# A change to a kernel

A Trainium2 kernel in Tile. Each change is traced through the code before it is run; then its result is given, and at the end why.

## The inputs

From the reference program:

~~~python
D_MODEL = 2048
BATCH = 1
SEQ = 256
DEPTH = 1
HEAD_DIM = 128
RET_HEADS = 8
GDN_HEADS = 8
RET_WIDTH = RET_HEADS * HEAD_DIM
GDN_WIDTH = GDN_HEADS * HEAD_DIM
MIX_WIDTH = RET_WIDTH + GDN_WIDTH
D_FF = 5632
CHUNK = 64
CONV_K = 4
ROPE_THETA = 10000.0
EPS = 1e-6
N_IN = 4 * RET_WIDTH + 4 * GDN_WIDTH + 2 * GDN_HEADS
kernel_name = "hybrid_retention_gdn_macaron"
_drawn_inputs = setup_inputs
def setup_inputs(seed: int = 0) -> dict:
    key = jax.random.key(seed)
    ks = jax.random.split(key, 20)
    f32 = jnp.float32
    def nrm(k, shape, fan_in):
        return jax.random.normal(k, shape, f32) * fan_in ** -0.5
    def gain(k, shape):
        return 1.0 + 0.02 * jax.random.normal(k, shape, f32)
    x = jax.random.normal(ks[0], (BATCH, SEQ, D_MODEL), f32)
    positions = jnp.broadcast_to(jnp.arange(SEQ, dtype=jnp.int32), (BATCH, SEQ))
    dt = jnp.exp(jax.random.uniform(ks[10], (DEPTH, GDN_HEADS), f32, np.log(1e-3), np.log(1e-1)))
    return {
        "x": x,
        "positions": positions,
        "norm_ffn1_w": gain(ks[1], (DEPTH, D_MODEL)),
        "ffn1_w_gate": nrm(ks[2], (DEPTH, D_MODEL, D_FF), D_MODEL),
        "ffn1_w_up": nrm(ks[3], (DEPTH, D_MODEL, D_FF), D_MODEL),
        "ffn1_w_down": nrm(ks[4], (DEPTH, D_FF, D_MODEL), D_FF),
        "norm_mix_w": gain(ks[5], (DEPTH, D_MODEL)),
        "w_in": nrm(ks[6], (DEPTH, D_MODEL, N_IN), D_MODEL),
        "conv_w": nrm(ks[7], (DEPTH, CONV_K, 3 * GDN_WIDTH), CONV_K),
        "gdn_a_log": jnp.log(jax.random.uniform(ks[8], (DEPTH, GDN_HEADS), f32, 1.0, 16.0)),
        "gdn_dt_bias": dt + jnp.log(-jnp.expm1(-dt)),
        "gdn_norm_w": gain(ks[9], (DEPTH, HEAD_DIM)),
        "w_out": nrm(ks[11], (DEPTH, MIX_WIDTH, D_MODEL), MIX_WIDTH),
        "norm_ffn2_w": gain(ks[12], (DEPTH, D_MODEL)),
        "ffn2_w_gate": nrm(ks[13], (DEPTH, D_MODEL, D_FF), D_MODEL),
        "ffn2_w_up": nrm(ks[14], (DEPTH, D_MODEL, D_FF), D_MODEL),
        "ffn2_w_down": nrm(ks[15], (DEPTH, D_FF, D_MODEL), D_FF),
        "norm_final_w": gain(ks[16], (D_MODEL,)),
    }
def setup_inputs(seed=0):
    import zlib
    import numpy as np
    out = dict(_drawn_inputs(seed))
    spreads = {}
    factors = {'norm_ffn1_w': 5.081,
     'norm_mix_w': 2.872,
     'gdn_norm_w': 19.204,
     'norm_ffn2_w': 25.845,
     'norm_final_w': 24.518}
    for name, (base, spread) in spreads.items():
        noise = np.random.default_rng([zlib.crc32(name.encode()), seed]).standard_normal(out[name].shape)
        drawn = base * np.exp(spread * noise) if base else spread * noise
        out[name] = __import__('jax').numpy.asarray(drawn.astype(out[name].dtype))
    for name, factor in factors.items():
        out[name] = (out[name] * factor).astype(out[name].dtype)
    return out
~~~

## The kernel

This version passes the check below. Parts that the changes do not touch are left out, as marked.

~~~python
# ... lines 1 to 5 stand in the diff
from concourse import mybir
from concourse._compat import with_exitstack
F32 = mybir.dt.float32
F32R = mybir.dt.float32r
AF = mybir.ActivationFunctionType
ALU = mybir.AluOpType
PSUM = bass.MemoryType.PSUM
P = 128
T = 256
NT = T // P
D = 2048
KD = D // P
FF = 5632
NB = 512
HD = 128
NH = 8
EPS = 1e-6
NLEV = 7
HALF = P // 2
LEV0 = 4
B0 = 1 << LEV0
RET_W = NH * HD
O_RQ, O_RK, O_RV, O_RG = 0, RET_W, 2 * RET_W, 3 * RET_W
O_GQ, O_GK, O_GV, O_GZ = (4 * RET_W + i * RET_W for i in range(4))
O_AB = 8 * RET_W
N_IN = 8 * RET_W + 2 * NH
C_ID = 0
C_U = C_ID + P
C_SL = C_U + P
# ... lines 35 to 37 left out
C_LEV = C_EYE + B0
C_INVF = C_LEV + (NLEV - LEV0) * HALF
C_DEC = C_INVF + 64
# ... lines 41 to 51 left out
    same = r // B0 == s // B0
# ... lines 53 to 56 left out
        left = i % (2 << k) < 1 << k
# ... lines 58 to 64 left out
        dec = np.where(rel >= 0, np.exp(lg * np.maximum(rel, 0)), 0.0) * HD ** -0.5
# ... lines 66 to 68 left out
def hybrid_layer(ctx: ExitStack, tc: tile.TileContext, a: dict, out: bass.AP):
    nc = tc.nc
    V, S, G, PE = nc.vector, nc.scalar, nc.gpsimd, nc.tensor
    const = ctx.enter_context(tc.tile_pool(name="const", bufs=1))
    keep = ctx.enter_context(tc.tile_pool(name="keep", bufs=1))
    small = ctx.enter_context(tc.tile_pool(name="small", bufs=2))
    wraw = ctx.enter_context(tc.tile_pool(name="wraw", bufs=4))
    wsp = ctx.enter_context(tc.tile_pool(name="wsp", bufs=3))
    acc = ctx.enter_context(tc.tile_pool(name="acc", bufs=4, space=PSUM))
    mx = ctx.enter_context(tc.tile_pool(name="mx", bufs=4, space=PSUM))
    x = keep.tile([P, NT, D], F32, name="x")
    xv = a["x"][0].rearrange("(t p) d -> p t d", p=P)
    ident = const.tile([P, P], F32, name="ident")
# ... lines 82 to 88 left out
    def weight_piece(src, k, n):
        raw = wraw.tile([P, k, n], F32, name="raw")
        nc.sync.dma_start(raw, src)
        hi = wsp.tile([P, k, n], F32R, name="whi")
        S.copy(hi, raw)
        lo = wsp.tile([P, k, n], F32R, name="wlo")
        V.tensor_tensor(lo, raw, hi.bitcast(F32), ALU.subtract)
        return hi, lo
# ... lines 97 to 132 stand in the diff
        return xh[:, k, :], xl[:, k, :]
    def transposed_split(hi, lo, k0, src, n):
        for i in range(0, n, 2):
            pt = mx.tile([P, 2, T], F32, name="mx")
            for j in range(2):
                for t in range(NT):
                    PE.transpose(pt[:, j, t * P:(t + 1) * P], src[:, t, (i + j) * P:(i + j + 1) * P], ident)
            split(hi[:, k0 + i:k0 + i + 2, :], lo[:, k0 + i:k0 + i + 2, :], pt)
# ... lines 141 to 144 left out
    def norm_block(ssq, i, b):
        kb = NB // P
        for k in range(b * kb, (b + 1) * kb, 2):
            pt = mx.tile([P, 2, T], F32, name="mx")
            for j in range(2):
                for t in range(NT):
                    PE.transpose(pt[:, j, t * P:(t + 1) * P], x[:, t, (k + j) * P:(k + j + 1) * P], ident)
            for j in range(2):
                w = nwt[:, i, k + j:k + j + 1]
                hi, lo = xh[:, k + j, :], xl[:, k + j, :]
                S.mul(hi, pt[:, j, :], w)
                V.scalar_tensor_tensor(lo, pt[:, j, :], w, hi.bitcast(F32), ALU.mult, ALU.subtract)
        square_sum(ssq, b)
# ... lines 158 to 162 left out
    def power(dst, src, e, w):
        G.tensor_tensor(dst, src, cexp[e][:, 0:1].broadcast_to([P, w]), ALU.pow)
    def row_factor(ssq):
        r = small.tile([P, NT], F32, name="rms")
        V.tensor_reduce(r, ssq, mybir.AxisListType.X, ALU.add)
        V.tensor_scalar(r, r, 1.0 / D, EPS, ALU.mult, ALU.add)
        q = small.tile([P, NT], F32, name="rfac")
        power(q, r, -0.5, NT)
        return q
    def ffn(idx, factor, after, lead=None):
        wg, wu, wd = a[f"ffn{idx}_w_gate"][0], a[f"ffn{idx}_w_up"][0], a[f"ffn{idx}_w_down"][0]
        nblk = FF // NB
        halves = [range(0, (nblk + 1) // 2), range((nblk + 1) // 2, nblk)]
        kb = NB // P
        rf = None
        with tc.tile_pool(name=f"ffn{idx}", bufs=1) as hp, tc.tile_pool(name=f"ffe{idx}", bufs=2) as ep:
            hh = hp.tile([P, len(halves[0]) * kb, T], F32R, name="hh")
            hl = hp.tile([P, len(halves[0]) * kb, T], F32R, name="hl")
            for hf in halves:
                rows = [(k, k) for k in range(KD)]
# ... lines 183 to 195 stand in the diff
                        rf = factor()
                    sg = ep.tile([P, NT, NB], F32, name="sg")
                    for t in range(NT):
                        S.activation(sg[:, t, :], g[t], AF.Silu, scale=rf[:, t:t + 1])
                    u = u or product(x_left, wu, rows, b * NB)
                    h = ep.tile([P, NT, NB], F32, name="h")
# ... lines 202 to 204 left out
                r0 = hf[0] * kb
                rows = [(k, r0 + k) for k in range(len(hf) * kb)]
                for b in range(D // NB):
                    o = product(lambda k: (hh[:, k, :], hl[:, k, :]), wd, rows, b * NB)
                    for t in range(NT):
                        xs = x[:, t, b * NB:(b + 1) * NB]
                        V.scalar_tensor_tensor(xs, o[t], 0.5, xs, ALU.mult, ALU.add)
                    if hf is halves[1]:
                        after(b)
    ssq1, ssq2, ssq3, ssq4 = (small.tile([P, NT, D // NB], F32, name=f"ssq{i}", bufs=1) for i in range(4))
    def start(b):
# ... lines 216 to 244 stand in the diff
        def last(b):
            square_sum(ssq4, b)
            for t in range(NT):
                xs = x[:, t, b * NB:(b + 1) * NB]
                V.tensor_tensor(xs, xs, nw[:, b * NB:(b + 1) * NB], ALU.mult)
        ffn(2, lambda: row_factor(ssq3), last)
        rf = row_factor(ssq4)
        ov = out[0].rearrange("(t p) d -> p t d", p=P)
        for b in range(2):
            cs = slice(b * D // 2, (b + 1) * D // 2)
            V.tensor_scalar_mul(x[:, 0, cs], x[:, 0, cs], rf[:, 0:1])
# ... lines 256 to 266 stand in the diff
    NG = NH // GH
    GW = GH * HD
    with ExitStack() as ctx:
        mk = ctx.enter_context(tc.tile_pool(name="mk", bufs=1))
        sm = ctx.enter_context(tc.tile_pool(name="sm", bufs=1))
        pb = ctx.enter_context(tc.tile_pool(name="pb", bufs=2))
        rt = ctx.enter_context(tc.tile_pool(name="rt", bufs=1))
        cst = mk.tile([P, C_DEC - P], F32, name="cst")
        nc.scalar.dma_start(cst, a["cst"][:, P:C_DEC])
        def C(o, n=P):
            return cst[:, o - P:o - P + n]
        U, SL = C(C_U), C(C_SL)
        alog = mk.tile([P, NH], F32, name="alog")
        nc.scalar.dma_start(alog, a["gdn_a_log"][0].partition_broadcast(P))
        dtb = mk.tile([P, NH], F32, name="dtb")
        nc.scalar.dma_start(dtb, a["gdn_dt_bias"][0].partition_broadcast(P))
        gnw = mk.tile([P, HD], F32, name="gnw")
        nc.scalar.dma_start(gnw, a["gdn_norm_w"][0].partition_broadcast(P))
        cw = mk.tile([P, 24, 4], F32, name="cw")
# ... lines 286 to 387 stand in the diff
                for j in range(2):
                    for t in range(NT):
                        PE.transpose(pt[:, j, t * P:(t + 1) * P], src[:, t, (i + j) * P:(i + j + 1) * P], ident)
                for j in range(2):
                    w = cw[:, ct0 + i + j, :]
                    yy = y[:, i + j, :]
                    S.mul(yy, pt[:, j, :], w[:, 3:4])
# ... lines 395 to 404 stand in the diff
                PE.transpose(pt[:, j, :], src[:, j, c * P:(c + 1) * P], ident)
            return pt
        def square_sums(pt, dst):
            junk = sm.tile([P, P], F32, name="junk")
            for j in range(GH):
                S.activation(junk, pt[:, j, :], AF.Square, accum_out=dst[:, j:j + 1])
        def four(f):
            pt = mx.tile([P, GH, P], F32, name="mx")
            for j in range(GH):
                lhsT, rhs = f(j)
                PE.matmul(pt[:, j, :], lhsT=lhsT, rhs=rhs, start=True, stop=True)
# ... lines 416 to 436 stand in the diff
            power(nk, ss[:, 0, :], 0.5, NT * GH)
            ck = sm.tile([P, NT, GH], F32, name="ck")
            V.reciprocal(ck, ss[:, 0, :].rearrange("p (a b) -> p a b", a=NT))
# ... lines 440 to 449 stand in the diff
                              start=True, stop=True)
                for c in range(NT):
                    V.scalar_tensor_tensor(Nt[:, j, c, :], pt[:, c, 0, :], ck[:, c, j:j + 1], dec[:, hs + j, c, :],
                                           ALU.mult, ALU.mult)
                V.tensor_tensor(At[:, j], pt[:, :, 1, :], dec[:, hs + j], ALU.mult)
            X = gd.tile([P, GH * NT, P], F32, name="X")
            Y = gd.tile([P, GH * NT, P], F32, name="Y")
            Ntf = Nt.rearrange("p h c t -> p (h c) t")
            quads = [slice(q, q + 4) for q in range(0, GH * NT, 4)]
            def quad(n, f):
                pt = mx.tile([P, 4, n], F32, name="mx")
                for i in range(4):
                    lhsT, rhs = f(i)
                    PE.matmul(pt[:, i, :], lhsT=lhsT, rhs=rhs, start=True, stop=True)
                return pt
            def transpose_quad(src):
                pt = mx.tile([P, 4, P], F32, name="mx")
                for i in range(4):
                    PE.transpose(pt[:, i, :], src[:, i, :], ident)
# ... lines 469 to 503 stand in the diff
                            PE.matmul(d[:HALF, i, :], lhsT=Pm[:, i, :], rhs=Y[:, sl.start + i, HALF:], start=True, stop=True)
                        V.tensor_tensor(Yr, Yr, d[:HALF], ALU.subtract)
            Yv = Y.rearrange("p (h c) t -> p h c t", c=NT)
            w = gd.tile([P, NT, GH, P], F32, name="w", tag="X")
# ... lines 508 to 521 stand in the diff
            G.tensor_tensor(sq, of, of, ALU.mult)
            so = sm.tile([P, NT * GH], F32, name="so")
            V.tensor_reduce(so, sq, mybir.AxisListType.X, ALU.add)
            V.tensor_scalar(so, so, 1.0 / HD, None, ALU.mult)
# ... lines 526 to 554 stand in the diff
            for t in range(NT):
                cb = cosT[:, t, :].unsqueeze(1).unsqueeze(1).broadcast_to([P, GH, 2, 64])
                sb = sinT[:, t, :].unsqueeze(1).broadcast_to([P, GH, 64])
                G.tensor_tensor(t2[:, t, :, 0, :], sv[:, t, :, 1, :], sb, ALU.mult)
                G.tensor_tensor(t2[:, t, :, 1, :], sv[:, t, :, 0, :], sb, ALU.mult)
# ... lines 560 to 565 stand in the diff
                for j in range(2):
# ... lines 567 to 582 stand in the diff
                PE.matmul(pt[:, T:T + P], lhsT=kT[:, j, P:], rhs=qT[:, j, P:], start=True, stop=True)
# ... lines 584 to 590 stand in the diff
                PE.matmul(op[0][:, j, :], lhsT=scs[j][:, 0:P], rhs=v[:, 0, vj], start=True, stop=True)
            for j in range(GH):
                vj = slice(j * HD, (j + 1) * HD)
                PE.matmul(op[1][:, j, :], lhsT=scs[j][:, P:T], rhs=v[:, 0, vj], start=True, stop=False)
                PE.matmul(op[1][:, j, :], lhsT=scs[j][:, T:], rhs=v[:, 1, vj], start=False, stop=True)
            mv = sm.tile([P, NT * GH, 2], F32, name="mv")
            for t in range(NT):
                for j in range(GH):
                    bs = sm.tile([P, 6], F32, name="bs", bufs=4)
                    V.bn_stats(bs, op[t][:, j, :])
                    V.bn_aggr(mv[:, t * GH + j, :], bs)
            ve = sm.tile([P, NT * GH], F32, name="ve")
            V.tensor_scalar(ve, mv[:, :, 1], EPS, None, ALU.add)
            rs = sm.tile([P, NT * GH], F32, name="rs")
            power(rs, ve, -0.5, NT * GH)
            o = rt.tile([P, NT, GH, P], F32, name="rd")
            for t in range(NT):
                for j in range(GH):
# ... lines 609 to 631 stand in the diff
def kernel(**inputs):
    import concourse.bacc as _bacc
    from concourse.bass_utils import run_bass_kernel_spmd as _run
    nc = _bacc.Bacc("TRN2", target_bir_lowering=False, num_devices=1)
    host = {n: np.ascontiguousarray(inputs[n]) for n in _INS}
    norms = [host.pop(n)[0] for n in ("norm_ffn1_w", "norm_mix_w", "norm_ffn2_w")]
# ... lines 638 to 640 left out
    arrays, args = {}, {}
    for name, v in host.items():
        arrays[f"in_{name}_dram"] = v
        args[name] = nc.dram_tensor(f"in_{name}_dram", v.shape, mybir.dt.from_np(v.dtype), kind="ExternalInput").ap()
# ... lines 645 to 649 left out
~~~

## The check

Each version is built for the chip and then run in the instruction-level simulator with its race detector on. The run must end, and the outputs must be finite and agree with the reference within bounds. A version can fail by a data race, a semaphore race, a deadlock, NaN or inf, wrong values, a read of memory that it has not written, or a refusal by the build. The simulator fills memory that was never written with NaN and refuses most reads of bytes that still belong to an earlier tile. Tile gives a tile its slot at its first write; tiles of one tag take their slots in the order in which the code first writes them, while other ready work may be reordered; a deadlock over slots is found when the kernel is built.

## Change 1, to the kernel above

~~~diff
--- before.py
+++ after.py
@@ -1,5 +1,7 @@
 import math
+from collections import deque
 from contextlib import ExitStack
+from itertools import islice
 import numpy as np
 import concourse.bass as bass
 import concourse.tile as tile
@@ -97,36 +99,36 @@
     def split(hi, lo, src):
         S.copy(hi, src)
         V.tensor_tensor(lo, src, hi.bitcast(F32), ALU.subtract)
-    def product_steps(left, w, rows, c0):
+    def product_units(left, w, rows, c0):
         accs = [acc.tile([P, NB], F32, name="acc") for _ in range(NT)]
         n = len(rows)
-        kp = 2
-        def step(k0):
-            grp = rows[k0:k0 + kp]
-            r0 = grp[0][1]
-            src = w[r0 * P:(r0 + len(grp)) * P, c0:c0 + NB].rearrange("(k p) f -> p k f", p=P)
-            hi, lo = weight_piece(src, len(grp), NB)
-            for j, (kl, _) in enumerate(grp):
-                first, last = k0 + j == 0, k0 + j == n - 1
-                lh, ll = left(kl)
-                for t in range(NT):
-                    o = accs[t]
-                    sh = lh[:, t * P:(t + 1) * P]
-                    sl = ll[:, t * P:(t + 1) * P]
-                    PE.matmul(o, lhsT=sh, rhs=hi[:, j, :], start=first, stop=False)
-                    PE.matmul(o, lhsT=sh, rhs=lo[:, j, :], start=False, stop=False)
-                    PE.matmul(o, lhsT=sl, rhs=hi[:, j, :], start=False, stop=last)
-        return accs, [lambda k0=k0: step(k0) for k0 in range(0, n, kp)]
+        def units():
+            for k0 in range(0, n, 2):
+                grp = rows[k0:k0 + 2]
+                r0 = grp[0][1]
+                src = w[r0 * P:(r0 + len(grp)) * P, c0:c0 + NB].rearrange("(k p) f -> p k f", p=P)
+                hi, lo = weight_piece(src, len(grp), NB)
+                for j, (kl, _) in enumerate(grp):
+                    first, last = k0 + j == 0, k0 + j == n - 1
+                    lh, ll = left(kl)
+                    for t in range(NT):
+                        o = accs[t]
+                        sh = lh[:, t * P:(t + 1) * P]
+                        sl = ll[:, t * P:(t + 1) * P]
+                        PE.matmul(o, lhsT=sh, rhs=hi[:, j, :], start=first, stop=False)
+                        PE.matmul(o, lhsT=sh, rhs=lo[:, j, :], start=False, stop=False)
+                        PE.matmul(o, lhsT=sl, rhs=hi[:, j, :], start=False, stop=last)
+                        yield
+        return accs, units()
     later = []
     def do_later():
         for f in later:
             f()
         later.clear()
     def product(*args):
-        accs, steps = product_steps(*args)
-        for i, step in enumerate(steps):
-            step()
-            if i == 0:
+        accs, units = product_units(*args)
+        for i, _ in enumerate(units):
+            if i == 2 * NT - 1:
                 do_later()
         return accs
     def x_left(k):
@@ -183,13 +185,12 @@
                 for i, b in enumerate(hf):
                     u = None
                     if b == 0 and lead:
-                        g, gs = product_steps(x_left, wg, rows, 0)
-                        u, us = product_steps(x_left, wu, rows, 0)
-                        n = len(gs) * NB // D
+                        g, gs = product_units(x_left, wg, rows, 0)
+                        u, us = product_units(x_left, wu, rows, 0)
                         for xb in range(D // NB):
                             lead(xb)
-                            for step in gs[xb * n:(xb + 1) * n] + us[xb * n:(xb + 1) * n]:
-                                step()
+                            for units in (gs, us):
+                                deque(islice(units, NT * kb), 0)
                     else:
                         g = product(x_left, wg, rows, b * NB)
                     if rf is None:
@@ -216,29 +217,16 @@
         load_x(b)
         norm_block(ssq1, 0, b)
     ffn(1, lambda: row_factor(ssq1), lambda b: later.append(lambda: norm_block(ssq2, 1, b)), start)
-    do_later()
     with tc.tile_pool(name="gd", bufs=1) as gd:
-        env = dict(x_left=x_left, ident=ident, mx=mx, product=product, power=power,
-                   transposed_split=transposed_split, weight_piece=weight_piece)
-        mixed = mixer(tc, a, row_factor(ssq2), gd, env)
-        rows = [(4 * i + j, r0 + j) for i, (r0, _, _) in enumerate(mixed) for j in range(4)]
-        def m_left(k):
-            return tuple(p[:, k % 4, :] for p in mixed[k // 4][1:])
-        for b0 in range(0, D // NB, 2):
-            pair = [product_steps(m_left, a["w_out"][0], rows, b * NB) for b in (b0, b0 + 1)]
-            n = len(pair[0][1]) * 3 // 4
-            for part in (slice(0, n), slice(n, None)):
-                for b, (o, steps) in zip((b0, b0 + 1), pair):
-                    for step in steps[part]:
-                        step()
-                    if part.stop is None:
-                        for t in range(NT):
-                            xs = x[:, t, b * NB:(b + 1) * NB]
-                            V.tensor_tensor(xs, o[t], xs, ALU.add)
-                        later.append(lambda b=b: norm_block(ssq3, 2, b))
-                    elif b0:
-                        do_later()
-    do_later()
+        def mixed_out(o, b):
+            for t in range(NT):
+                xs = x[:, t, b * NB:(b + 1) * NB]
+                V.tensor_tensor(xs, o[t], xs, ALU.add)
+            later.append(lambda: norm_block(ssq3, 2, b))
+        env = dict(x_left=x_left, ident=ident, mx=mx, product=product, product_units=product_units, power=power,
+                   transposed_split=transposed_split, weight_piece=weight_piece, do_later=do_later, mixed_out=mixed_out,
+                   row_factor=lambda: row_factor(ssq2))
+        mixer(tc, a, gd, env)
     with tc.tile_pool(name="nrm2", bufs=1) as nrm:
         nw = nrm.tile([P, D], F32, name="normw")
         nc.scalar.dma_start(nw, a["norm_final_w"].partition_broadcast(P))
@@ -256,11 +244,11 @@
             S.mul(x[:, 1, cs], x[:, 1, cs], rf[:, 1:2])
             nc.sync.dma_start(ov[:, 0, cs], x[:, 0, cs])
             nc.scalar.dma_start(ov[:, 1, cs], x[:, 1, cs])
-def mixer(tc, a, rf, gd, env):
+def mixer(tc, a, gd, env):
     nc = tc.nc
     V, S, G, PE = nc.vector, nc.scalar, nc.gpsimd, nc.tensor
-    x_left, ident, mx, product, power, transposed_split, weight_piece = (
-        env[k] for k in ("x_left", "ident", "mx", "product", "power", "transposed_split", "weight_piece"))
+    x_left, ident, mx, power, transposed_split = (env[k] for k in ("x_left", "ident", "mx", "power", "transposed_split"))
+    product, product_units, weight_piece = (env[k] for k in ("product", "product_units", "weight_piece"))
     w_in = a["w_in"][0]
     rows = [(k, k) for k in range(KD)]
     GH = 4
@@ -286,102 +274,129 @@
         nc.scalar.dma_start(cw, a["conv_w"])
         ones = mk.tile([P, 1], F32, name="ones")
         V.memset(ones, 1.0)
+        chains = deque()
+        def run(units):
+            wait = 0
+            for _ in units:
+                wait -= 1
+                while wait <= 0 and chains:
+                    n = next(chains[0], None)
+                    if n is None:
+                        chains.popleft()
+                    else:
+                        wait = n
+        def finish_chains():
+            while chains:
+                deque(chains.popleft(), 0)
+        rf, gs = [], {}
+        def evacuated(col, dst=None, func=AF.Copy):
+            ps, units = product_units(x_left, w_in, rows, col)
+            run(units)
+            if dst is None:
+                dst = pb.tile([P, NT, NB], F32, name="pe")
+            for t in range(NT):
+                S.activation(dst[:, t, :], ps[t], func, scale=rf[0][:, t:t + 1])
+            return dst
+        rowsel = mk.tile([P, B0 - 1, P], F32, name="rowsel")
         cosT = mk.tile([P, NT, 64], F32, name="cosT")
         sinT = mk.tile([P, NT, 64], F32, name="sinT")
-        posi = sm.tile([P, NT], mybir.dt.int32, name="posi")
-        nc.scalar.dma_start(posi, a["positions"][0].rearrange("(t p) -> p t", p=P))
-        posf = sm.tile([P, NT], F32, name="posf")
-        V.tensor_copy(posf, posi)
-        ang = sm.tile([P, NT, 64], F32, name="ang")
-        for t in range(NT):
-            V.tensor_scalar_mul(ang[:, t, :], C(C_INVF, 64), posf[:, t:t + 1])
-        full = 2.0 * math.pi
-        parts, rest = [], full
-        for _ in range(5):
-            f, e = math.frexp(rest)
-            parts.append(math.ldexp(math.floor(f * 2 ** 11), e - 11))
-            rest -= parts[-1]
-        magic = 1.5 * 2 ** 23
-        turns = sm.tile([P, NT, 64], F32, name="turns")
-        th = sm.tile([P, NT, 64], F32R, name="th")
-        tl = sm.tile([P, NT, 64], F32, name="tl")
-        for _ in range(2):
-            V.tensor_scalar(turns, ang, 1.0 / full, None, ALU.mult)
-            V.tensor_scalar(turns, turns, magic, magic, ALU.add, ALU.subtract)
-            V.tensor_copy(th, turns)
-            V.tensor_tensor(tl, turns, th.bitcast(F32), ALU.subtract)
-            for part in parts:
-                for tx in (th.bitcast(F32), tl):
-                    V.scalar_tensor_tensor(ang, tx, -part, ang, ALU.mult, ALU.add)
-        V.tensor_scalar(ang, ang, -math.pi, math.pi, ALU.max, ALU.min)
-        S.activation(sinT, ang, AF.Sin)
-        V.scalar_tensor_tensor(ang, ang, -1.0, ang, ALU.mult, ALU.min)
-        V.tensor_scalar(ang, ang, math.pi / 2, None, ALU.add)
-        S.activation(cosT, ang, AF.Sin)
-        rowsel = mk.tile([P, B0 - 1, P], F32, name="rowsel")
-        for j in range(B0 - 1):
-            src = ident.rearrange("p (n r) -> p n r", r=B0)[:, :, j:j + 1].broadcast_to([P, P // B0, B0])
-            G.tensor_copy(rowsel[:, j, :].rearrange("p (n r) -> p n r", r=B0), src)
-        src = w_in[:, O_AB:O_AB + 2 * NH].rearrange("(k p) f -> p k f", p=P)
-        hi, lo = weight_piece(src, KD, 2 * NH)
-        abt = mx.tile([P, 512], F32, name="mx")
-        for k in range(KD):
-            xhk, xlk = x_left(k)
-            for i, (lhsT, rhs) in enumerate(((hi, xhk), (lo, xhk), (hi, xlk))):
-                PE.matmul(abt[:2 * NH, :T], lhsT=lhsT[:, k, :], rhs=rhs, start=k + i == 0, stop=k == KD - 1 and i == 2)
-        abc = sm.tile([2 * NH, T], F32, name="abc")
-        S.copy(abc, abt[:2 * NH, :T])
-        ab = mx.tile([P, NT, 2 * NH], F32, name="mx")
-        sab = sm.tile([P, NT, 2 * NH], F32, name="sab")
-        for t in range(NT):
-            PE.transpose(ab[:, t, :], abc[:, t * P:(t + 1) * P], ident[:2 * NH, :2 * NH])
-            S.mul(sab[:, t, :], ab[:, t, :], rf[:, t:t + 1])
-        z = sm.tile([P, NT, NH], F32, name="z")
-        for t in range(NT):
-            V.tensor_tensor(z[:, t, :], sab[:, t, :NH], dtb, ALU.add)
-        az = sm.tile([P, NT, NH], F32, name="az")
-        V.scalar_tensor_tensor(az, z, -1.0, z, ALU.mult, ALU.min)
-        S.activation(az, az, AF.Exp)
-        eb = sm.tile([P, NT, NH], F32, name="eb")
-        S.activation(eb, sab[:, :, NH:], AF.Exp, scale=-1.0)
-        ea = sm.tile([P, NH], F32, name="ea")
-        S.activation(ea, alog, AF.Exp)
-        S.activation(az, az, AF.Ln, bias=ones)
-        V.scalar_tensor_tensor(z, z, 0.0, az, ALU.max, ALU.add)
         g = mk.tile([P, NT, NH], F32, name="g")
-        for t in range(NT):
-            V.scalar_tensor_tensor(g[:, t, :], z[:, t, :], -1.0, ea, ALU.mult, ALU.mult)
         beta = mk.tile([P, NT, NH], F32, name="beta")
-        V.tensor_scalar(eb, eb, 1.0, None, ALU.add)
-        V.reciprocal(beta, eb)
-        gp = mx.tile([P, 512], F32, name="mx")
-        for c in range(NT):
-            PE.matmul(gp[:, c * NH:(c + 1) * NH], lhsT=U, rhs=g[:, c, :], start=True, stop=True)
-        PE.matmul(gp[:, NT * NH:(NT + 1) * NH], lhsT=SL, rhs=g[:, 0, :], start=True, stop=True)
         eg = mk.tile([P, NT + 1, NH], F32, name="eg")
-        S.activation(eg.rearrange("p a b -> p (a b)"), gp[:, :(NT + 1) * NH], AF.Exp)
         kdl = eg[:, NT, :]
         dec = mk.tile([P, NH, NT, P], F32, name="dec")
-        for h0 in range(0, NH, 2):
-            dp = mx.tile([P, 4, P], F32, name="mx")
-            gu = pb.tile([P, 4, P], F32, name="pe")
-            for i in range(4):
-                h, c = h0 + i // 2, i % 2
-                V.tensor_scalar_mul(gu[:, i, :], U, g[:, c, h:h + 1])
-            PE.matmul(dp, lhsT=SL, rhs=gu, start=True, stop=True)
-            dv = dec[:, h0:h0 + 2].rearrange("p h c t -> p (h c) t")
-            S.activation(dv, dp, AF.Exp)
-            G.tensor_tensor(dv, dv, U.unsqueeze(1).broadcast_to([P, 4, P]), ALU.mult)
-        def evacuated(col, dst=None, func=AF.Copy):
-            ps = product(x_left, w_in, rows, col)
-            if dst is None:
-                dst = pb.tile([P, NT, NB], F32, name="pe")
-            for t in range(NT):
-                S.activation(dst[:, t, :], ps[t], func, scale=rf[:, t:t + 1])
-            return dst
+        def gates_chain():
+            env["do_later"]()
+            rf.append(env["row_factor"]())
+            yield 8
+            src = w_in[:, O_AB:O_AB + 2 * NH].rearrange("(k p) f -> p k f", p=P)
+            hi, lo = weight_piece(src, KD, 2 * NH)
+            abt = mx.tile([P, 512], F32, name="mx")
+            for k in range(KD):
+                xhk, xlk = x_left(k)
+                for i, (lhsT, rhs) in enumerate(((hi, xhk), (lo, xhk), (hi, xlk))):
+                    PE.matmul(abt[:2 * NH, :T], lhsT=lhsT[:, k, :], rhs=rhs, start=k + i == 0, stop=k == KD - 1 and i == 2)
+            abc = sm.tile([2 * NH, T], F32, name="abc")
+            S.copy(abc, abt[:2 * NH, :T])
+            yield 2
+            ab = mx.tile([P, NT, 2 * NH], F32, name="mx")
+            sab = sm.tile([P, NT, 2 * NH], F32, name="sab")
+            for t in range(NT):
+                PE.transpose(ab[:, t, :], abc[:, t * P:(t + 1) * P], ident[:2 * NH, :2 * NH])
+                S.mul(sab[:, t, :], ab[:, t, :], rf[0][:, t:t + 1])
+            yield 1
+            z = sm.tile([P, NT, NH], F32, name="z")
+            for t in range(NT):
+                V.tensor_tensor(z[:, t, :], sab[:, t, :NH], dtb, ALU.add)
+            az = sm.tile([P, NT, NH], F32, name="az")
+            V.scalar_tensor_tensor(az, z, -1.0, z, ALU.mult, ALU.min)
+            S.activation(az, az, AF.Exp)
+            eb = sm.tile([P, NT, NH], F32, name="eb")
+            S.activation(eb, sab[:, :, NH:], AF.Exp, scale=-1.0)
+            ea = sm.tile([P, NH], F32, name="ea")
+            S.activation(ea, alog, AF.Exp)
+            S.activation(az, az, AF.Ln, bias=ones)
+            V.scalar_tensor_tensor(z, z, 0.0, az, ALU.max, ALU.add)
+            for t in range(NT):
+                V.scalar_tensor_tensor(g[:, t, :], z[:, t, :], -1.0, ea, ALU.mult, ALU.mult)
+            V.tensor_scalar(eb, eb, 1.0, None, ALU.add)
+            V.reciprocal(beta, eb)
+            yield 12
+            gp = mx.tile([P, 512], F32, name="mx")
+            for c in range(NT):
+                PE.matmul(gp[:, c * NH:(c + 1) * NH], lhsT=U, rhs=g[:, c, :], start=True, stop=True)
+            PE.matmul(gp[:, NT * NH:(NT + 1) * NH], lhsT=SL, rhs=g[:, 0, :], start=True, stop=True)
+            S.activation(eg.rearrange("p a b -> p (a b)"), gp[:, :(NT + 1) * NH], AF.Exp)
+            for h0 in range(0, NH, 2):
+                gu = pb.tile([P, 4, P], F32, name="pe")
+                for i in range(4):
+                    h, c = h0 + i // 2, i % 2
+                    V.tensor_scalar_mul(gu[:, i, :], U, g[:, c, h:h + 1])
+                yield 2
+                dp = mx.tile([P, 4, P], F32, name="mx")
+                PE.matmul(dp, lhsT=SL, rhs=gu, start=True, stop=True)
+                dv = dec[:, h0:h0 + 2].rearrange("p h c t -> p (h c) t")
+                S.activation(dv, dp, AF.Exp)
+                G.tensor_tensor(dv, dv, U.unsqueeze(1).broadcast_to([P, 4, P]), ALU.mult)
+            for j in range(B0 - 1):
+                src = ident.rearrange("p (n r) -> p n r", r=B0)[:, :, j:j + 1].broadcast_to([P, P // B0, B0])
+                G.tensor_copy(rowsel[:, j, :].rearrange("p (n r) -> p n r", r=B0), src)
+        def rotary_chain():
+            posi = sm.tile([P, NT], mybir.dt.int32, name="posi")
+            nc.scalar.dma_start(posi, a["positions"][0].rearrange("(t p) -> p t", p=P))
+            posf = sm.tile([P, NT], F32, name="posf")
+            V.tensor_copy(posf, posi)
+            ang = sm.tile([P, NT, 64], F32, name="ang")
+            for t in range(NT):
+                V.tensor_scalar_mul(ang[:, t, :], C(C_INVF, 64), posf[:, t:t + 1])
+            full = 2.0 * math.pi
+            parts, rest = [], full
+            for _ in range(5):
+                f, e = math.frexp(rest)
+                parts.append(math.ldexp(math.floor(f * 2 ** 11), e - 11))
+                rest -= parts[-1]
+            magic = 1.5 * 2 ** 23
+            turns = sm.tile([P, NT, 64], F32, name="turns")
+            th = sm.tile([P, NT, 64], F32R, name="th")
+            tl = sm.tile([P, NT, 64], F32, name="tl")
+            for _ in range(2):
+                V.tensor_scalar(turns, ang, 1.0 / full, None, ALU.mult)
+                V.tensor_scalar(turns, turns, magic, magic, ALU.add, ALU.subtract)
+                V.tensor_copy(th, turns)
+                V.tensor_tensor(tl, turns, th.bitcast(F32), ALU.subtract)
+                for part in parts:
+                    for tx in (th.bitcast(F32), tl):
+                        V.scalar_tensor_tensor(ang, tx, -part, ang, ALU.mult, ALU.add)
+            V.tensor_scalar(ang, ang, -math.pi, math.pi, ALU.max, ALU.min)
+            S.activation(sinT, ang, AF.Sin)
+            V.scalar_tensor_tensor(ang, ang, -1.0, ang, ALU.mult, ALU.min)
+            V.tensor_scalar(ang, ang, math.pi / 2, None, ALU.add)
+            S.activation(cosT, ang, AF.Sin)
+            return
+            yield
         def bc(ap, n=P):
             return ap.unsqueeze(2).broadcast_to([P, ap.shape[1], n])
-        def convolved(src, ct0, dst):
+        def conv_chain(src, ct0, dst):
             y = pb.tile([P, GH, T], F32, name="y")
             for i in range(0, GH, 2):
                 pt = mx.tile([P, 2, T], F32, name="mx")
@@ -395,10 +410,8 @@
                     for lag in (1, 2, 3):
                         V.scalar_tensor_tensor(yy[:, lag:], pt[:, j, :T - lag], w[:, 3 - lag:4 - lag], yy[:, lag:],
                                                ALU.mult, ALU.add)
-            if dst is None:
-                dst = y
+                yield 2
             S.activation(dst, y, AF.Silu)
-            return dst
         def tokens(src, c):
             pt = mx.tile([P, GH, P], F32, name="mx")
             for j in range(GH):
@@ -416,21 +429,22 @@
             return pt
         def b4(ap):
             return ap.unsqueeze(1).broadcast_to([P, 4, ap.shape[1]])
-        def delta_group(gi):
-            hs, cs = gi * GH, gi * GW
-            kq = gd.tile([P, GH, 2, T], F32, name="kq")
+        gates, mixed = {}, []
+        def delta_chain(gi, kq, vT):
+            hs = gi * GH
             kT, qT = kq[:, :, 0, :], kq[:, :, 1, :]
-            convolved(evacuated(O_GK + cs), 8 + hs, kT)
-            convolved(evacuated(O_GQ + cs), hs, qT)
-            vT = convolved(evacuated(O_GV + cs), 16 + hs, None)
+            yield 8
             ss = sm.tile([P, 2, NT * GH], F32, name="ss")
             kd = gd.tile([P, GH, P], F32, name="kd")
             for c in range(NT):
+                if c:
+                    yield 2
                 pt = tokens(kT, c)
                 square_sums(pt, ss[:, 0, c * GH:(c + 1) * GH])
                 if c == 0:
                     V.tensor_tensor(kd, pt, bc(kdl[:, hs:hs + GH]), ALU.mult)
             for c in range(NT):
+                yield 2
                 square_sums(tokens(qT, c), ss[:, 1, c * GH:(c + 1) * GH])
             V.tensor_scalar(ss, ss, EPS, None, ALU.add)
             nk = sm.tile([P, NT * GH], F32, name="nk")
@@ -440,10 +454,12 @@
             V.tensor_tensor(ck, ck, beta[:, :, hs:hs + GH], ALU.mult)
             vh = gd.tile([P, NT, GH, P], F32, name="vh")
             for c in range(NT):
+                yield 2
                 V.tensor_tensor(vh[:, c], tokens(vT, c), bc(nk[:, c * GH:(c + 1) * GH]), ALU.mult)
             Nt = gd.tile([P, GH, NT, P], F32, name="Nt")
             At = gd.tile([P, GH, NT, P], F32, name="At")
             for j in range(GH):
+                yield 2
                 pt = mx.tile([P, NT, 2, P], F32, name="mx")
                 for c in range(NT):
                     PE.matmul(pt[:, c], lhsT=kT[:, j, c * P:(c + 1) * P], rhs=kq[:, j, :, c * P:(c + 1) * P],
@@ -469,35 +485,46 @@
                 return pt
             Nd = gd.tile([P, GH * NT, B0], F32, name="Nd")
             Xd = gd.tile([P, GH * NT, B0], F32, name="Xd")
+            yield 3
             for sl in quads:
                 nm = gd.tile([P, 4, P], F32, name="nm", tag="Pm", bufs=2)
                 V.tensor_tensor(nm, transpose_quad(Ntf[:, sl]), b4(C(C_NEG)), ALU.mult)
                 V.tensor_reduce(Nd[:, sl], nm.rearrange("p i (n c) -> p i c n", c=B0), mybir.AxisListType.X, ALU.add)
             G.tensor_copy(Xd, C(C_EYE, B0).unsqueeze(1).broadcast_to([P, GH * NT, B0]))
+            yield 3
             for j in range(B0 - 1):
                 pt = mx.tile([P, GH * NT, B0], F32, name="mx")
                 PE.matmul(pt, lhsT=rowsel[:, j, :], rhs=Xd, start=True, stop=True)
                 xn = gd.tile([P, GH * NT, B0], F32, name="xn")
                 V.tensor_tensor(xn, pt, Nd[:, :, j:j + 1].broadcast_to([P, GH * NT, B0]), ALU.mult)
                 V.tensor_tensor(Xd, Xd, xn, ALU.add)
+                yield 2
             for sl in quads:
                 G.tensor_tensor(X[:, sl].rearrange("p i (n c) -> p i n c", c=B0),
                                 Xd[:, sl].unsqueeze(2).broadcast_to([P, 4, P // B0, B0]),
                                 b4(C(C_BLK)).rearrange("p i (n c) -> p i n c", c=B0), ALU.mult)
+            yield 3
+            for sl in quads:
                 S.copy(Y[:, sl], transpose_quad(X[:, sl]))
             for lev in range(LEV0, NLEV):
                 b = 1 << lev
                 msk = b4(C(C_LEV + (lev - LEV0) * HALF, HALF))
-                for sl in quads:
-                    Xl = X[:, sl].rearrange("p i (n two b) -> p i n two b", two=2, b=b)[:, :, :, 0, :]
-                    Pm = gd.tile([P, 4, HALF], F32, name="Pm", bufs=2)
-                    V.tensor_tensor(Pm, quad(HALF, lambda i: (Ntf[:, sl.start + i, :], Xl[:, i])), msk, ALU.mult)
-                    if lev < NLEV - 1:
+                left = [X[:, sl].rearrange("p i (n two b) -> p i n two b", two=2, b=b)[:, :, :, 0, :] for sl in quads]
+                pms = []
+                yield 2
+                for sl, Xl in zip(quads, left):
+                    pms.append(gd.tile([P, 4, HALF], F32, name="Pm", bufs=2))
+                    V.tensor_tensor(pms[-1], quad(HALF, lambda i: (Ntf[:, sl.start + i, :], Xl[:, i])), msk, ALU.mult)
+                yield 2
+                if lev < NLEV - 1:
+                    for sl, Xl, Pm in zip(quads, left, pms):
                         d = quad(HALF, lambda i: (Y[:, sl.start + i, :], Pm[:, i, :]))
-                        d = d.rearrange("p i (n b) -> p i n b", b=b)
-                        V.tensor_tensor(Xl, Xl, d, ALU.subtract)
+                        V.tensor_tensor(Xl, Xl, d.rearrange("p i (n b) -> p i n b", b=b), ALU.subtract)
+                    yield 2
+                    for sl in quads:
                         S.copy(Y[:, sl], transpose_quad(X[:, sl]))
-                    else:
+                else:
+                    for sl, Pm in zip(quads, pms):
                         d = mx.tile([P, 4, HALF], F32, name="mx")
                         Yr = Y[:HALF, sl, HALF:]
                         for i in range(4):
@@ -508,14 +535,19 @@
             o = gd.tile([P, NT, GH, P], F32, name="o", tag="Nt")
             st = gd.tile([P, GH, P], F32, name="st")
             eg1 = bc(eg[:, 1, hs:hs + GH])
+            yield 2
             V.tensor_tensor(w[:, 0], four(lambda j: (Yv[:, j, 0, :], vh[:, 0, j, :])), bc(ck[:, 0, :]), ALU.mult)
+            yield 2
             S.copy(st, four(lambda j: (kd[:, j, :], w[:, 0, j, :])))
+            S.copy(o[:, 0], four(lambda j: (At[:, j, 0, :], w[:, 0, j, :])))
+            yield 2
             ks = gd.tile([P, GH, P], F32, name="ks", tag="Pm", bufs=2)
             V.tensor_tensor(ks, four(lambda j: (kT[:, j, P:], st[:, j, :])), eg1, ALU.mult)
             V.tensor_tensor(vh[:, 1], vh[:, 1], ks, ALU.subtract)
+            V.tensor_tensor(o[:, 1], four(lambda j: (qT[:, j, P:], st[:, j, :])), eg1, ALU.mult)
+            yield 3
             V.tensor_tensor(w[:, 1], four(lambda j: (Yv[:, j, 1, :], vh[:, 1, j, :])), bc(ck[:, 1, :]), ALU.mult)
-            S.copy(o[:, 0], four(lambda j: (At[:, j, 0, :], w[:, 0, j, :])))
-            V.tensor_tensor(o[:, 1], four(lambda j: (qT[:, j, P:], st[:, j, :])), eg1, ALU.mult)
+            yield 2
             V.tensor_tensor(o[:, 1], o[:, 1], four(lambda j: (At[:, j, 1, :], w[:, 1, j, :])), ALU.add)
             of = o.rearrange("p c h e -> p (c h) e")
             sq = pb.tile([P, NT * GH, P], F32, name="sq", bufs=1)
@@ -526,29 +558,40 @@
             V.scalar_tensor_tensor(so, ss[:, 1, :], EPS * HD, so, ALU.mult, ALU.add)
             fac = sm.tile([P, NT * GH], F32, name="fac")
             power(fac, so, -0.5, NT * GH)
-            return of, fac
-        def delta_gate(gi):
-            zs = mk.tile([P, NT, NB], F32, name=f"gate{gi}")
-            evacuated(O_GZ + gi * GW, zs, AF.Silu)
-            for c in range(NT):
-                zv = zs[:, c, :].rearrange("p (h e) -> p h e", h=GH)
-                G.tensor_tensor(zv, zv, gnw.unsqueeze(1).broadcast_to([P, GH, HD]), ALU.mult)
-            return zs
-        def delta_out(zs, of, fac):
+            zs = gates[gi]
             for c in range(NT):
                 for j in range(GH):
                     i = c * GH + j
                     mj = zs[:, c, j * HD:(j + 1) * HD]
                     V.scalar_tensor_tensor(mj, of[:, i, :], fac[:, i:i + 1], mj, ALU.mult, ALU.mult)
-        def mixed_heads(r0, src, *tags):
+        def delta_gate(gi):
+            gates[gi] = zs = mk.tile([P, NT, NB], F32, name=f"gate{gi}")
+            evacuated(O_GZ + gi * GW, zs, AF.Silu)
+            for c in range(NT):
+                zv = zs[:, c, :].rearrange("p (h e) -> p h e", h=GH)
+                G.tensor_tensor(zv, zv, gnw.unsqueeze(1).broadcast_to([P, GH, HD]), ALU.mult)
+        def delta_products(gi):
+            hs, cs = gi * GH, gi * GW
+            k = evacuated(O_GK + cs)
+            kq = gd.tile([P, GH, 2, T], F32, name="kq")
+            chains.append(conv_chain(k, 8 + hs, kq[:, :, 0, :]))
+            q = evacuated(O_GQ + cs)
+            chains.append(conv_chain(q, hs, kq[:, :, 1, :]))
+            v = evacuated(O_GV + cs)
+            vT = gd.tile([P, GH, T], F32, name="vT", tag="ml")
+            chains.append(conv_chain(v, 16 + hs, vT))
+            chains.append(delta_chain(gi, kq, vT))
+        def mixed_chain(r0, src, tags):
             if len(tags) == 1:
                 both = gd.tile([P, 2, GH, T], F32R, name=f"m{r0}", tag=tags[0])
                 parts = both[:, 0], both[:, 1]
             else:
                 parts = [gd.tile([P, GH, T], F32R, name=f"m{n}{r0}", tag=tag) for n, tag in zip("hl", tags)]
-            transposed_split(*parts, 0, src, GH)
-            return r0, *parts
-        def rotated(src, dst):
+            mixed.append((r0, *parts))
+            for i in range(0, GH, 2):
+                yield 2
+                transposed_split(parts[0][:, i:i + 2], parts[1][:, i:i + 2], 0, src[:, :, i * HD:(i + 2) * HD], 2)
+        def rotated_chain(src, dst):
             r = pb.tile([P, NT, GH, 2, 64], F32, name="y")
             t2 = pb.tile([P, NT, GH, 2, 64], F32, name="sq", bufs=1)
             sv = src.rearrange("p t (h a d) -> p t h a d", h=GH, a=2)
@@ -560,6 +603,7 @@
                 V.tensor_tensor(r[:, t], sv[:, t], cb, ALU.mult)
                 V.tensor_tensor(r[:, t, :, 0, :], r[:, t, :, 0, :], t2[:, t, :, 0, :], ALU.subtract)
                 V.tensor_tensor(r[:, t, :, 1, :], r[:, t, :, 1, :], t2[:, t, :, 1, :], ALU.add)
+            yield 6
             rv = r.rearrange("p t h a d -> p t h (a d)")
             for i in range(0, GH, 2):
                 pt = mx.tile([P, 2, T], F32, name="mx")
@@ -567,16 +611,14 @@
                     for t in range(NT):
                         PE.transpose(pt[:, j, t * P:(t + 1) * P], rv[:, t, i + j, :], ident)
                 S.copy(dst[:, i:i + 2, :], pt)
-        def retention_group(gi):
-            hs, cs = gi * GH, gi * GW
+                yield 1
+        def retention_chain(hs, qT, kT, v, mg):
             rd = rt.tile([P, GH, T], F32, name="rd")
             nc.scalar.dma_start(rd.rearrange("p h t -> p (h t)"), a["cst"][:, C_DEC + hs * T:C_DEC + (hs + GH) * T])
-            qT = rt.tile([P, GH, T], F32, name="rqT")
-            kT = rt.tile([P, GH, T], F32, name="rkT")
-            rotated(evacuated(O_RQ + cs), qT)
-            rotated(evacuated(O_RK + cs), kT)
+            yield 4
             scs = []
             for j in range(GH):
+                yield 1
                 sc = rt.tile([P, 384], F32, name="sc", bufs=4)
                 pt = mx.tile([P, 512], F32, name="mx")
                 PE.matmul(pt[:, 0:T], lhsT=kT[:, j, 0:P], rhs=qT[:, j, :], start=True, stop=True)
@@ -584,7 +626,7 @@
                 V.tensor_tensor(sc[:, :T], pt[:, :T], rd[:, j, :], ALU.mult)
                 V.tensor_tensor(sc[:, T:], pt[:, T:T + P], rd[:, j, :P], ALU.mult)
                 scs.append(sc)
-            v = evacuated(O_RV + cs, rt.tile([P, NT, NB], F32, name="rv"))
+            yield 2
             op = [mx.tile([P, GH, P], F32, name="mx") for _ in range(NT)]
             for j in range(GH):
                 vj = slice(j * HD, (j + 1) * HD)
@@ -609,23 +651,44 @@
                     i = t * GH + j
                     V.tensor_scalar(o[:, t, j, :], op[t][:, j, :], mv[:, i, 0:1], rs[:, i:i + 1],
                                     ALU.subtract, ALU.mult)
-            return o
-        def retention_out(gi, o):
-            mg = evacuated(O_RG + gi * GW, None, AF.Silu)
             for t in range(NT):
                 V.tensor_tensor(mg[:, t, :], o[:, t].rearrange("p h e -> p (h e)"), mg[:, t, :], ALU.mult)
+        def retention_products(gi):
+            hs, cs = gi * GH, gi * GW
+            q = evacuated(O_RQ + cs)
+            qT = rt.tile([P, GH, T], F32, name="rqT")
+            chains.append(rotated_chain(q, qT))
+            k = evacuated(O_RK + cs)
+            kT = rt.tile([P, GH, T], F32, name="rkT")
+            chains.append(rotated_chain(k, kT))
+            v = evacuated(O_RV + cs, rt.tile([P, NT, NB], F32, name="rv"))
+            mg = evacuated(O_RG + cs, None, AF.Silu)
+            chains.append(retention_chain(hs, qT, kT, v, mg))
             return mg
-        d0 = delta_group(0)
-        gates = [delta_gate(gi) for gi in range(NG)]
-        delta_out(gates[0], *d0)
-        d1 = delta_group(1)
-        r0 = retention_out(0, retention_group(0))
-        delta_out(gates[1], *d1)
-        mixed = [mixed_heads(NH, gates[0], "kq"), mixed_heads(NH + GH, gates[1], "X", "Y"),
-                 mixed_heads(0, r0, "At", "Nt")]
-        r1 = retention_out(1, retention_group(1))
-        mixed.append(mixed_heads(GH, r1, "vh", "ml"))
-        return mixed
+        chains.append(gates_chain())
+        delta_products(0)
+        delta_gate(0)
+        delta_gate(1)
+        chains.append(rotary_chain())
+        delta_products(1)
+        r0 = retention_products(0)
+        chains.append(mixed_chain(NH, gates[0], ["kq"]))
+        chains.append(mixed_chain(NH + GH, gates[1], ["X", "Y"]))
+        chains.append(mixed_chain(0, r0, ["At", "Nt"]))
+        r1 = retention_products(1)
+        chains.append(mixed_chain(GH, r1, ["vh", "ml"]))
+        order = [(4 * i + j, r0 + j) for i, r0 in enumerate((NH, NH + GH, 0, GH)) for j in range(4)]
+        def m_left(k):
+            return tuple(p[:, k % 4, :] for p in mixed[k // 4][1:])
+        pair = [product_units(m_left, a["w_out"][0], order, b * NB) for b in range(2)]
+        for _, units in pair:
+            run(islice(units, 3 * GH * NT))
+        finish_chains()
+        for b, (o, units) in enumerate(pair):
+            deque(units, 0)
+            env["mixed_out"](o, b)
+        for b in range(2, D // NB):
+            env["mixed_out"](product(m_left, a["w_out"][0], order, b * NB), b)
 _INS = ["x", "positions", "norm_ffn1_w", "ffn1_w_gate", "ffn1_w_up", "ffn1_w_down", "norm_mix_w", "w_in", "conv_w",
         "gdn_a_log", "gdn_dt_bias", "gdn_norm_w", "w_out", "norm_ffn2_w", "ffn2_w_gate", "ffn2_w_up", "ffn2_w_down",
         "norm_final_w"]
~~~

### Trace

1. The hunks, in order.
   - Imports gain `deque` and `islice`.
   - `product_steps` becomes the generator `product_units`, with one `yield` per (k, t). `product` calls `do_later` at unit index 3.
   - The `lead` path of `ffn` slices units. It touches `acc`, `xh` and `xl`.
   - The driver loses two `do_later()` calls, and w_out moves into `mixer` through `mixed_out`.
   - `mixer` gains a FIFO `chains` and `run`. Gates, rotary, conv, delta, rotated, retention and mixed work become generators. They touch tags `pe`, `y`, `sq`, `mx`, `kq`, `ml`, `X`, `Y`, `Nt`, `At`, `Pm`, `vh`, `rd`, `rqT`, `rkT`, `rv`.
   - Levels and the output stage are reordered. The end of the mixer runs the w_out pair and the remaining blocks.

2. Generator arithmetic. With 16 rows and NT=2, a product has 32 units, four per weight group. In `lead`, `NT * kb` = 2*4 = 8 units is 4 k-tiles, and `lead(xb)` writes exactly `xh[4xb..4xb+3]`. Four trips give 32 units, so every matmul is emitted: the last one precedes its yield, and nothing follows. `islice` does not pull an extra item, so no group past the written k starts early. `i == 2 * NT - 1` = 3 is the end of the first group, where the old `i == 0` step ended.

3. Removed `do_later()` after ffn1: who writes `xh[12..15]` and the last quarter of `ssq2`? The first `evacuated` runs unit 1 (k=0, already normalised); `run` then calls `next` on `gates_chain`, which does `env["do_later"]()` and `rf.append(...)`. Units for k=12 come at unit 25, and the gate matmuls over all k come after. `rf[0]` is first used after this run. Closed.

4. Removed `do_later()` after the mixer: `mixed_out` for b=3 leaves one `norm_block(ssq3, 2, 3)`. ffn2's first `product` runs it after unit 4, before k=12 is read. `factor()` reads `ssq3` after that product. Blocks 0 and 1 run inside the product for b=2, and block 2 inside b=3; by then no w_in read of `xh` remains. Closed by program order, from which Tile derives its dependencies.

5. Gates chain by units: 1, 9, 11, 12, 24, 26, 28, 30, 32. At 32 the last `dp`, `dec` and `rowsel` are emitted and the chain pops, so it ends inside the first product. At unit 9 the outer group's `whi`/`wlo` are still needed by units 10 to 12 while `weight_piece` takes another slot. With bufs=3 the new pair does not need the open one's slot, and the earlier pairs have all their readers emitted. The accumulators sit in `acc` banks and `abt` in an `mx` bank; the Trainium skill's PSUM page says a start flag clears bits only over its own bank, so the open groups in `acc` keep their bits.

6. `pe`, bufs=2: can a third evacuation need a slot whose reader is emitted later? For group 0, K's conv runs at units 1, 3, 5 of the Q product, and Q's in the V product, so V takes K's slot after its readers. V's conv runs in the first gate product.

7. Delta chain length: 8+2+4+4+8+3+3+30+3+16+11 = 92 waits, entered at unit 5 of gate 0. Trips: tokens from 13, Nt at 25 to 31. `wait` resets per run, so the second product has Nd and Xd at unit 1, and the fifteen substitutions at 4 to 32. The third product has X at 1, Y at 4, levels 6 to 20, w at 22, st/o at 24, ks at 26, w1 at 29, and the end at 31. Rotary then runs whole at 31. The third product is K of group 1, so chain 0 ends before that group's conv is emitted and before its `kq` or `vT` is first written. `gates[0]` is already filled.

8. Group 1: V's conv and the delta chain begin in the RQ product and end at unit 31 of RV. `rotated_chain(q)` emits its reads of RQ's `pe` there too. The slots are V1 on A, RQ on B, RK on A (V1's conv reads were emitted in the RQ run), and `mg` on B after RQ's reads. `rv` has its own tile. The RG run finishes both rotations by unit 11. So no slot wait forms a cycle.

9. Retention 0 and three mixed chains run in the RQ1 product: 1, 5, 6 to 9, 11; then 13, 15, 17, 19, 21, 23. `mg0` is therefore consumed before RK1 wants slot B. `rqT`, `rkT` and `rv` of group 1 are first written after retention 0's reads. `o` in tag `rd` is first written after the score multiplies read the decay tile.

10. w_out: `3 * GH * NT` = 24 units is k 0..11, using `mixed[0..2]`, all appended. Retention 1 and the last mixed chain end at unit 15 of the first run, so `mixed[3]` exists before k=12. The order of appends NH, NH+GH, 0, GH matches `order`. The pair holds 4 `acc` tiles, equal to bufs; b=2's wait is for b=0's add, which is already emitted.

11. Level reorder: both `Pm` tiles live at once, equal to bufs=2; each quad's Pm reads only its own X before its update, then Y is refreshed. The arithmetic is unchanged. `o[:, 0]` is written earlier in tag `Nt`, but after the last `Ntf` read at level 6. Is `w[:, 0]` written before it is read by `At`? Yes, one stage earlier.

12. Tags and space: `vT` takes `ml`, [P,4,256] fp32, the size of the existing `ml` tile; `kq`, `X` and `vh` keep their sizes, so space does not grow. No `mx` tile is kept across a yield, apart from already consumed ones; retention's two `op` tiles fit in 4. `transposed_split` gets a 2-head slice of hi, lo and src with k0=0, so indices agree. The GpSimd operations touch SBUF tiles only.

13. Weighing: no step left a reader ahead of its writer, and no slot needs a tile whose readers wait on it. The riskiest access is the `pe` rotation with deferred readers, closed by the delta chain ending at unit 31 of its third product. Lines left out, such as `square_sum`, are called as before. The forecast is a pass.

Verdict before the run: it passes the check (chance of passing: 88 in 100).

### Result

The version passed the check.

## Why change 1 passed

A near version deadlocked:

~~~text
DeadlockException: Deadlock detected!
Tile rd_8397 (needed by I-8398, InstTensorScalarPtr from kernel.py::649) is waiting for a slot of tag 'rd' (without tag= or offset=, a tile's tag is its name) of pool 'rt' (bufs=1); all of that tag's slots are held by rd_8293.
Tile whi_9364 (needed by I-9365, InstTensorCopy from kernel.py::95) is waiting for a slot of tag 'whi' (without tag= or offset=, a tile's tag is its name) of pool 'wsp' (bufs=3); all of that tag's slots are held by whi_9238, whi_9256, whi_9346.
[cut]
~~~

From that version to this one:

~~~diff
--- before.py
+++ after.py
@@ -613,5 +613,8 @@
                 S.copy(dst[:, i:i + 2, :], pt)
                 yield 1
-        def retention_chain(qT, kT, rd, v, mg):
+        def retention_chain(hs, qT, kT, v, mg):
+            rd = rt.tile([P, GH, T], F32, name="rd")
+            nc.scalar.dma_start(rd.rearrange("p h t -> p (h t)"), a["cst"][:, C_DEC + hs * T:C_DEC + (hs + GH) * T])
+            yield 4
             scs = []
             for j in range(GH):
@@ -653,6 +656,4 @@
         def retention_products(gi):
             hs, cs = gi * GH, gi * GW
-            rd = rt.tile([P, GH, T], F32, name="rd")
-            nc.scalar.dma_start(rd.rearrange("p h t -> p (h t)"), a["cst"][:, C_DEC + hs * T:C_DEC + (hs + GH) * T])
             q = evacuated(O_RQ + cs)
             qT = rt.tile([P, GH, T], F32, name="rqT")
@@ -663,5 +664,5 @@
             v = evacuated(O_RV + cs, rt.tile([P, NT, NB], F32, name="rv"))
             mg = evacuated(O_RG + cs, None, AF.Silu)
-            chains.append(retention_chain(qT, kT, rd, v, mg))
+            chains.append(retention_chain(hs, qT, kT, v, mg))
             return mg
         chains.append(gates_chain())
~~~

The tightest place is tag `rd` of pool `rt`, bufs=1. It holds the decay table and also `o = rt.tile([P, NT, GH, P], F32, name="rd")`. A tag's tiles are first written in code order (the check's rule), so the slot must go decay 0, `o` 0, decay 1, `o` 1.

The near version started the decay DMA in `retention_products`. Group 1's DMA then came before the RQ product of group 1, inside which retention chain 0 is emitted: decay 1 ahead of `o` 0. The message agrees: `rd_8397`, needed by an InstTensorScalarPtr (likely `V.tensor_scalar(o[:, t, j, :], ...)`), waits on `rd_8293`, likely decay 1.

Decay 1 is freed only by group 1's score multiplies, which need `kT`. The transposes that make it likely wait in the code order of tag `mx`, behind those of group 0's mixed chain, which read `mg` after its multiply by `o` 0. The `whi` wait is likely downstream; the message is cut.

Here the DMA opens `retention_chain`, behind a FIFO. Chain 0 writes and consumes `o` 0 at unit 11 of the RQ product of group 1. Chain 1 is appended after the RG product and writes its decay at unit 1 of the first w_out run. `yield 4` then places the first score at unit 6.

On a chip. No chip run of this version is shown, and a pass in the simulator leaves that open.

The trace in hindsight. Steps 8 and 9 decided it: recounted, retention 0 runs at units 1, 5, 6 to 9 and 11, and `mg0` is consumed before RK of group 1 needs its `pe` slot.

Step 3 is false in "`rf[0]` is first used after this run". `gates_chain` uses it in `S.mul(sab[:, t, :], ab[:, t, :], rf[0][:, t:t + 1])` at unit 11 of that same run; the append at unit 1 still precedes it. Step 1 also miscounts: the driver hunk deletes three `do_later()` calls, the third being the one under `elif b0:` in the old w_out loop; nothing later in the trace rests on that count.

Step 9 orders `o` against its own group's decay table only. It does not set decay 1 against `o` 0, the order that broke the near version, and step 13 names `pe` as the riskiest access instead. The pass settles the `pe`, `acc` and `wsp` slot doubts for the build. The counts in steps 5 to 7 and 10 hold on recount.

To carry over. When work is deferred into queued generators, list the first writes of every bufs=1 tag across both groups in emission order, including differently purposed tiles that share a name, and check that each holder's last reader does not depend on the next holder.
